# A change to a kernel

A Trainium2 kernel in raw Bass. Each change is traced through the code before it is run; then its result is given, and at the end why.

## The inputs

From the reference program:

~~~python
D_MODEL = 2048
BATCH = 1
SEQ = 256
DEPTH = 1
GRID_W = 64
CTX_LEN = 256
N_MIXERS = 3
N_LAYERS_A = (DEPTH + 2) // N_MIXERS
N_LAYERS_B = (DEPTH + 1) // N_MIXERS
N_LAYERS_C = DEPTH // N_MIXERS
NORM_EPS = 1e-6
ROPE_THETA = 10000.0
SSM_D_INNER = 2 * D_MODEL
SSM_HEAD_DIM = 64
SSM_HEADS = SSM_D_INNER // SSM_HEAD_DIM
SSM_STATE = 128
SSM_GROUPS = 8
SSM_CONV = 3
SSM_CHUNK = 128
SSM_CONV_DIM = SSM_D_INNER + 2 * SSM_GROUPS * SSM_STATE
SSM_IN_DIM = SSM_D_INNER + SSM_CONV_DIM + 2 * SSM_HEADS
HEAD_DIM = 128
WIN_HEADS = D_MODEL // HEAD_DIM
WIN_KV_HEADS = 4
WINDOW = 128
BLOCK = 128
DIFF_HEADS = D_MODEL // (2 * HEAD_DIM)
MOE_GROUPS = 4
MOE_EXPERTS_PER_GROUP = 8
MOE_EXPERTS = MOE_GROUPS * MOE_EXPERTS_PER_GROUP
MOE_TOP_K = 2
MOE_D_FF = D_MODEL // 4
MOE_BLOCK = 128
F32 = jnp.float32
kernel_name = "hybrid_ssd_swa_diffattn_hmoe_dit"
~~~

The reference program's inputs, by name, type and shape:

~~~text
x: float32 [1, 256, 2048]
c: float32 [1, 2048]
ctx: float32 [1, 256, 2048]
c_ctx: float32 [2048]
ada_w: float32 [1, 2048, 12288]
ada_b: float32 [1, 12288]
norm_g: float32 [1, 2, 2048]
ssm_w_in: float32 [1, 2048, 10368]
ssm_conv_w: float32 [1, 3, 6144]
ssm_conv_b: float32 [1, 6144]
ssm_a_log: float32 [1, 2, 64]
ssm_dt_bias: float32 [1, 2, 64]
ssm_d: float32 [1, 64]
ssm_norm_g: float32 [1, 4096]
ssm_w_out: float32 [1, 4096, 2048]
win_w_qkv: float32 [0, 2048, 3072]
win_q_g: float32 [0, 128]
win_k_g: float32 [0, 128]
win_sinks: float32 [0, 16]
win_w_out: float32 [0, 2048, 2048]
diff_w_qkv: float32 [0, 2048, 6144]
diff_q_g: float32 [0, 128]
diff_k_g: float32 [0, 128]
diff_lam: float32 [0, 4, 128]
diff_subln_g: float32 [0, 256]
diff_w_out: float32 [0, 2048, 2048]
moe_w_group: float32 [1, 2048, 4]
moe_b_group: float32 [1, 4]
moe_w_expert: float32 [1, 2048, 32]
moe_b_expert: float32 [1, 32]
moe_w_gate: float32 [1, 32, 2048, 512]
moe_w_up: float32 [1, 32, 2048, 512]
moe_w_down: float32 [1, 32, 512, 2048]
~~~

## The kernel

This version passes the check below. Parts that the changes do not touch are left out, as marked.

~~~python
from contextlib import ExitStack
import numpy as np
import concourse.bass as bass
from concourse import mybir
F32 = mybir.dt.float32
F32R = mybir.dt.float32r
I32 = mybir.dt.int32
U32 = mybir.dt.uint32
ALU = mybir.AluOpType
ACT = mybir.ActivationFunctionType
AX_X = mybir.AxisListType.X
P = 128
# ... lines 13 to 30 left out
SLOTS = 64
def build(nc, t):
    D = t["x"].shape[2]
    L = t["x"].shape[1]
    LC = t["ctx"].shape[1]
    T = L + LC
    KC = D // P
    TT = L // P
    DI = t["ssm_norm_g"].shape[1]
    IC = DI // P
    HEADS = t["ssm_d"].shape[1]
# ... lines 42 to 47 left out
    FF = t["moe_w_gate"].shape[3]
    FC = FF // P
    ROWS = 2 * L
    RPAD = ROWS + SLOTS
# ... lines 52 to 73 left out
    QW = KC // 2
    NQ = 2
    DW = FC // 2
    NT = 2 * NQ + DW
# ... lines 78 to 93 left out
    with ExitStack() as ctx:
        def sb(name, shape, dt=F32):
            return ctx.enter_context(nc.sbuf_tensor(name, shape, dt))
        def sem(name):
            return ctx.enter_context(nc.semaphore(name))
        ident = sb("ident", [P, P])
        ones = sb("ones", [P, P])
        tri_up = sb("tri_up", [P, P])
        tri_lo = sb("tri_lo", [P, P])
# ... lines 103 to 129 left out
        def at(name, kb, shape, dt=F32):
            size = int(np.prod(shape[1:])) * 4
            assert kb * KB + size <= ARENA, name
            return nc.alloc_sbuf_tensor_at(name, shape, dt, offset=base + int(kb * KB))
# ... lines 134 to 167 left out
        yh = at("yh", 32, [P, IC, L], F32R)
        yl = at("yl", 0, [P, IC, L], F32R)
        ysq = at("ysq", 152, [P, 2, L])
        a2c = arow[:, 0:ADA2]
        a2row = arow[0:ADA2, P:2 * P]
        gate_b = at("gate_b", 164, [P, D])
        shift_c, scale_c = a2c[:, KC:2 * KC], a2c[:, 2 * KC:3 * KC]
        scale_p = at("scale_p", 190.75, [P, KC])
        shift_p = at("shift_p", 190.875, [P, KC])
        rprod = at("rprod", 161, [P, KC, NG + NE])
        rsum = at("rsum", 163.5, [P, NG + NE])
        rstdB = at("rstdB", 191, [P, TT, P])
        rrow = at("rrow", 44, [P, ROWS])
        x1 = at("x1", 136, [P, TT, D])
        xg2 = at("xg2", 120, [P, TT, D])
        sqr1 = at("sqr1", 154, [P, 1536])
        x1T = at("x1T", 172, [P, KC, L])
        rw = at("rw", 188, [P, KC, NG + NE])
        rbias = at("rbias", 190.5, [P, NG + NE])
        iota_r = at("iota_r", 194, [P, RPAD])
        strict = at("strict", 193, [P, P])
        iota_e = at("iota_e", 51, [P, NE])
        iota_g = at("iota_g", 51.25, [P, NE])
        rt = at("rt", 48, [P, TT, 11, NE])
        pick = at("pick", 186, [P, TT, 3, NE])
        rs = at("rs", 184, [P, 16, NE])
        ridx = at("ridx", 187, [P, TT, 2, 8], U32)
        onehot = at("onehot", 32, [P, TT, ROWS], F32R)
        x1h = [at(f"x1h{i}", kb, [P, D], F32R) for i, kb in enumerate((36, 120))]
        x1l = at("x1l", 16, [P, TT, D], F32R)
        tokdiag = at("tokdiag", 36, [P, TT, 4, P])
        tokrow = at("tokrow", 40, [P, 4, L])
        xgT = at("xgT", 52, [P, KC, RPAD])
        wt = [at(f"wt{j}", kb, [P, 2 * D]) for j, kb in enumerate((88, 104, 152, 168, 120, 0))]
        osb = at("osb", 16, [P, 2, 512])
        gate5_h = at("gate5_h", 24, [P, 2, 512])
        xe = at("xe", 44, [P, KC, SLOTS])
        gsb = at("gsb", 28, [P, FF])
        gTb = at("gTb", 184, [P, L])
        wpair = at("wpair", 185, [P, 2, L])
        slot = at("slot", 193.5, [P, P])
# ... lines 209 to 217 stand in the diff
        cum_d = nc.dram_tensor("cum_d", (P, L), F32, kind="Internal").ap()
        yh_d = nc.dram_tensor("yh_d", (DI, L), F32, kind="Internal").ap()
        yl_d = nc.dram_tensor("yl_d", (DI, L), F32, kind="Internal").ap()
        mod_d = nc.dram_tensor("mod_d", (ADA2, P), F32, kind="Internal").ap()
        s_pack = sem("s_pack")
        s_small = sem("s_small")
        s_x = [sem(f"s_xin{i}") for i in range(2)]
        s_fr = [sem(f"s_fr{i}") for i in range(6)]
        s_const = sem("s_const")
        s_raw = [sem(f"s_raw{i}") for i in range(RAW)]
        s_ptr = sem("s_ptr")
        s_cvec = sem("s_cvec")
        s_ssq = sem("s_ssq")
        s_mean = sem("s_mean")
        s_rms = sem("s_rms")
        s_rstd = sem("s_rstd")
        s_xn = sem("s_xn")
        s_xt = sem("s_xt")
        s_xteV = sem("s_xteV")
        s_xteA = sem("s_xteA")
        s_ada = [sem(f"s_adaq{i}") for i in range(4)]
        s_bT = sem("s_bT")
        s_h = sem("s_h")
        s_hh = sem("s_hh")
        s_hl = sem("s_hl")
        s_hi = sem("s_hi")
        s_lo = sem("s_lo")
        s_win = sem("s_win")
        s_wh = sem("s_wh")
        s_kfree = sem("s_kfree")
        s_drain = sem("s_drain")
        s_cvA = sem("s_cvA")
        s_cvB = sem("s_cvB")
        s_th = sem("s_th")
        s_prod = sem("s_prod")
        s_T = sem("s_T")
        s_Tev = sem("s_Tev")
        s_dx = sem("s_dx")
        s_dtx = sem("s_dtx")
        s_dabs = sem("s_dabs")
        s_dexp = sem("s_dexp")
# ... lines 259 to 285 left out
        s_xTV = sem("s_xTV")
        s_x1h = sem("s_x1h")
        s_x1l = sem("s_x1l")
        s_xgM = sem("s_xgM")
        s_yout = sem("s_yout")
        s_yst = [sem(f"s_yst{i}") for i in range(2)]
        s_a1e = sem("s_a1e")
        s_a1T = sem("s_a1T")
        s_azero = sem("s_azero")
        s_asum = sem("s_asum")
        s_aadd = sem("s_aadd")
        s_ads = sem("s_ads")
        s_yld = [sem(f"s_yld{i}") for i in range(GROUPS)]
        s_ysq = sem("s_ysq")
        s_yss = sem("s_yss")
        s_yt = sem("s_yt")
        s_ysum = sem("s_ysum")
        s_a2 = sem("s_a2")
        s_a2T = sem("s_a2T")
        s_a2r = sem("s_a2r")
        s_mod = sem("s_mod")
        s_modb = sem("s_modb")
        s_xres = sem("s_xres")
        s_x1a = sem("s_x1a")
        s_x1 = sem("s_x1")
        s_logit = sem("s_logit")
        s_gmax = sem("s_gmax")
        s_gexp = sem("s_gexp")
        s_ediff = sem("s_ediff")
        s_eexp = sem("s_eexp")
        s_pick = sem("s_pick")
        s_rank = sem("s_rank")
        s_tabc = sem("s_tabc")
        s_tabr = sem("s_tabr")
        s_place = sem("s_place")
        s_rwl = sem("s_rwl")
        s_iota = sem("s_iota")
        s_xg = sem("s_xg")
        s_xgA = sem("s_xgA")
        s_tab = sem("s_tab")
        s_v = sem("s_v")
# ... lines 327 to 332 stand in the diff
        s_gs = sem("s_gs")
        s_hd = sem("s_hd")
        s_dn = [sem(f"s_dn{h}") for h in range(2)]
        s_diag = sem("s_diag")
        s_tbl = sem("s_tbl")
        s_osb = sem("s_osb")
        s_gTb = sem("s_gTb")
        s_cm = [sem(f"s_cm{h}") for h in range(2)]
        s_acc2 = sem("s_acc2")
        s_g5 = sem("s_g5")
        s_out = [sem(f"s_out{i}") for i in range(2)]
        block = ctx.enter_context(nc.Block())
        def a_view(slot):
            return raw[:, slot, :].rearrange("p (k n) -> p k n", k=4)
        def w_view(ring, slot):
            return ring[:, slot, :].rearrange("p (k n) -> p k n", k=KC)
        def front_tile(pos):
            j = FSLOT[pos]
            return raw[:, j, :] if j < RAW else fr[j - RAW][:, :]
        def front_sem(pos):
            j = FSLOT[pos]
            return s_raw[j] if j < RAW else s_fr[j - RAW]
        def raw_of(pos):
            return pos % RAW
        def raw_count(idx3, pos):
            return 16 * (idx3 + pos // RAW + 1)
        POS = {x: i for i, x in enumerate(LOADS)}
        def group_raw(g):
            return PRE // RAW + (len(LOADS) // RAW) * g
        @block.sync
        def _(sp):
            def front_load(pos):
                if pos == DT_POS:
                    src = w_in[:, :, DT0:DT0 + P]
                    dst = front_tile(pos).rearrange("p (k n) -> p k n", k=KC)
                else:
                    a = pos - (pos > DT_POS)
                    src = ada_tile(A1_ORDER[a // 4], a % 4)
                    dst = front_tile(pos).rearrange("p (k n) -> p k n", k=4)
                sp.dma_start(dst, src).then_inc(front_sem(pos), 16)
            def front_free(pos):
# ... lines 374 to 390 left out
            def slot_free(g, pos, first):
                if pos >= RAW:
                    (kind, n), bg = LOADS[pos - RAW], g
                elif not first:
# ... lines 395 to 402 left out
            def group_loads(g, first=False):
                for pos, (kind, n) in enumerate(LOADS):
                    if first and pos == 0:
                        continue
                    slot_free(g, pos, first)
# ... lines 408 to 414 left out
            group_loads(0, first=True)
# ... lines 416 to 423 left out
            for i, (nb, q) in enumerate(OTILES):
# ... lines 425 to 447 left out
                if i == OLAST[1] + 2:
                    sp.dma_start(x1[:, :, :], t["x"][0].rearrange("(t p) d -> p t d", p=P)).then_inc(s_xres, 16)
# ... lines 450 to 454 left out
            def up_gate(e, j):
                src, q = (w_gate, w_up)[j % 2], j // 2
                sp.dma_start(wt[j][:, :].rearrange("p (c n) -> p c n", c=QW),
                             src[e, :, QW * q:QW * q + QW, :].rearrange("o p c n -> (o p) c n")).then_inc(s_wt[j], 16)
            def down(e, w):
                sp.dma_start(wt[2 * NQ + w][:, :].rearrange("p (f n) -> p f n", f=2),
                             w_down[e, :, 2 * w:2 * w + 2, :].rearrange("o p f n -> (o p) f n")).then_inc(s_wt[2 * NQ + w], 16)
            sp.wait_ge(s_win, M_END)
            for j in range(2 * NQ):
# ... lines 464 to 473 left out
            for h in range(2):
                sp.dma_start(gate5_h[SLOTS * h:SLOTS * h + SLOTS, :, :],
                             mod_d[3 * KC:4 * KC, :].rearrange("(c h a) p -> h c (a p)", c=2, h=2)[h].partition_broadcast(SLOTS)).then_inc(s_g5, 16)
# ... lines 477 to 479 left out
            with sp.Fori(1, nrun) as r:
                e = sp.value_load(itab[0:1, bass.ds(r, 1)], min_val=0, max_val=NE - 1)
                last = sp.value_load(itab[0:1, bass.ds(r + 3 * TAB, 1)], min_val=0, max_val=TAB)
                for j in range(2 * NQ):
                    sp.wait_ge(s_gu[j % 2], last * NQ + (j // 2 + 1))
                    up_gate(bass.ds(e, 1), j)
                for w in range(DW):
                    for h in range(2):
                        sp.wait_ge(s_dn[h], last * FC + (2 * w + 2))
                    down(bass.ds(e, 1), w)
            for q in range(4 * TT):
                nb, tt = q % 4, q // 4
                sp.wait_ge(s_acc2, nblk * (4 * TT) + (4 + q + 1))
                sp.dma_start(t["out"][0, tt * P:(tt + 1) * P, nb * 512:nb * 512 + 512], x1[:, tt, nb * 512:nb * 512 + 512]).then_inc(s_out[q % 2], 16)
# ... lines 494 to 496 left out
        def _(pool):
            pool.memset(ident[:, :], 0.0).then_inc(s_const, 1)
# ... lines 499 to 502 left out
            pool.affine_select(out=ident[:, :], in_=ident[:, :], compare_op=ALU.not_equal, fill=1.0, base=0,
# ... lines 504 to 506 left out
            pool.affine_select(out=tri_lo[:, :], in_=ones[:, :], compare_op=ALU.is_ge, fill=0.0, base=0,
# ... lines 508 to 510 left out
            for i in range(2):
                rows = slice(HEADS * i, HEADS * (i + 1))
                pool.dma_start(cum_d[rows, :], dtw[rows, 6, 0:L]).then_inc(s_yst[i], 16)
# ... lines 514 to 570 left out
            pool.tensor_tensor(x1l[:, 1, :], x1[:, 1, :], x1h[1][:, :].bitcast(F32), ALU.subtract).then_inc(s_x1l, 1)
            pool.memset(xgT[:, :, ROWS:RPAD], 0.0).then_inc(s_iota, 1)
        @block.scalar
        def _(act):
# ... lines 575 to 600 left out
            for tt in (0, 2):
                act.activation(xrows[:, tt, :], xrows[:, tt, :], ACT.Copy, scale=rstd[:, tt:tt + 1]).then_inc(s_xn, 1)
            for k in range(1, KC, 2):
                act.wait_ge(s_xt, k + 1)
                act.activation(xnT[:, k, :], banks[k % 2][:, :], ACT.Copy).then_inc(s_xteA, 1)
            def round_rows(j):
                for k in range(4 * j, 4 * j + 4):
                    act.wait_ge(s_h, 2 * k + 2)
                    act.activation(hTh[:, k, :], xnT[:, k, :], ACT.Copy).then_inc(s_hh, 1)
            def conv_hi(g, n):
# ... lines 611 to 615 left out
                act.activation(whi[:, (n + 1) % 2, :], raw[:, raw_of(pos), :], ACT.Copy).then_inc(s_hi, 1)
# ... lines 617 to 619 left out
            act.activation(whi[:, 0, :], front_tile(DT_POS), ACT.Copy).then_inc(s_hi, 1)
# ... lines 621 to 652 left out
            def out_hi(i):
# ... lines 654 to 658 left out
                for j in range(4):
                    last = act.activation(whi[:, m % 2, 512 * j:512 * j + 512], raw[:, raw_of(OUT0 + i), 512 * j:512 * j + 512], ACT.Copy,
                                          scale=ngcol[:, 4 * q + j:4 * q + j + 1])
                last.then_inc(s_hi, 1)
            def turn_store(g, n):
                i = TURN_AT[n]
                act.wait_ge(s_T, NTURN * g + (i + 1))
                if n == 0:
                    act.activation(btok[:, :, :], TURN[:, 0:2 * P].rearrange("p (t n) -> p t n", t=2), ACT.Copy).then_inc(s_Tev, 1)
                else:
                    c = CHUNKS[n][1]
                    act.activation(xtok[:, :, P * c:P * c + P], TURN[:, :].rearrange("p (t n) -> p t n", t=4), ACT.Copy).then_inc(s_Tev, 1)
# ... lines 671 to 679 left out
            def steps(g, w, ssd):
                s = g - 1
                for n in range(NCH):
# ... lines 683 to 711 left out
                    if ssd and n == 2:
                        act.wait_ge(s_st, s + 1)
                        act.activation(st[:, 0, :], STK[0][:, :], ACT.Copy)
                        act.activation(st[:, 1, :], STK[1][:, :], ACT.Copy).then_inc(s_stev, 1)
                    if w and n in (2, 4, 7):
                        turn_store(g, {2: 0, 4: 2, 7: 5}[n])
            steps(0, True, False)
            with act.Fori(1, GROUPS - 1) as g:
                steps(g, True, True)
            steps(GROUPS - 1, True, True)
            steps(GROUPS, False, True)
            def square(c0, c1, out, count):
                for tt in range(TT):
                    act.wait_ge(s_x1, count + (tt if c0 else 0))
                    act.wait_ge(s_ssq, 4 + tt + (2 if c0 else 0))
                    act.activation(sqr1[:, 0:c1 - c0], x1[:, tt, c0:c1], ACT.Square, accum_out=ssq[:, out + tt:out + tt + 1]).then_inc(s_ssq, 1)
            for i in range(NCH + 1, NOT):
                out_hi(i)
                if i == OLAST[2] + 2:
                    act.wait_ge(s_mean, 2)
                    act.activation(rms[:, 4:6], ssq[:, 0:2], ACT.Sqrt).then_inc(s_rms, 1)
            for nb in range(3):
                for h in range(2):
                    act.wait_ge(s_xT, 2 * nb + h + 1)
                    act.activation(x1T[:, 4 * nb + 2 * h:4 * nb + 2 * h + 2, :], banks[2 * nb + h][:, :].rearrange("p (k t) -> p k t", k=2),
                                   ACT.Copy).then_inc(s_xTA, 1)
            square(0, 1536, 2, 6)
            square(1536, 2048, 6, 7)
            act.wait_ge(s_mean, 4)
            act.activation(rms[:, 6:8], ssq[:, 4:6], ACT.Sqrt).then_inc(s_rms, 1)
            for tt in range(TT):
                act.activation(x1h[1 - tt][:, :], x1[:, 1 - tt, :], ACT.Copy).then_inc(s_x1h, 1)
            for tt in range(TT):
                act.wait_ge(s_gmax, tt + 1)
                act.activation(rt[:, tt, 3, 0:NG], rt[:, tt, 0, 0:NG], ACT.Exp, bias=rt[:, tt, 2, 8:9],
                               accum_out=rt[:, tt, 3, 8:9]).then_inc(s_gexp, 1)
            for tt in range(TT):
                act.wait_ge(s_ediff, tt + 1)
                act.activation(rt[:, tt, 3, 10:11], rt[:, tt, 3, 9:10], ACT.Exp).then_inc(s_eexp, 1)
            for k in range(KC):
                act.wait_ge(s_xgM, k + 2)
                act.activation(xgT[:, k, 0:ROWS], xgT[:, k, 0:ROWS], ACT.Identity, bias=shift_p[:, k:k + 1]).then_inc(s_xgA, 1)
# ... lines 754 to 765 stand in the diff
        @block.vector
        def _(dve):
            chained = [0]
            def ch(ins):
                chained[0] += 1
                ins.then_inc(s_v, 1)
                dve.wait_ge(s_v, chained[0])
            dve.wait_ge(s_ptr, 1)
            ch(dve.tensor_copy(packs[:, :, :].rearrange("p a b -> p (a b)"), banks[3][:, 0:3 * P]))
            dve.tensor_scalar(tapc[:, 0:2, :], packs[:, 1, 0:96].rearrange("p (a b) -> p a b", a=2), 0.5, None, ALU.mult)
            dve.tensor_scalar(tapc[:, 2:4, :], packs[:, 2, 0:96].rearrange("p (a b) -> p a b", a=2), 0.5, None, ALU.mult)
            dve.tensor_scalar(cvec[:, :, :], packs[:, 0, 96:128].rearrange("p (s k) -> p k s", s=2), 0.5, None,
                              ALU.mult).then_inc(s_cvec, 1)
            dve.wait_ge(s_cvec, 2)
            ch(dve.scalar_tensor_tensor(cvec[:, :, :], cth[:, :, :], 1.0, cvec[:, :, :], ALU.add, ALU.mult))
            dve.wait_ge(s_const, 7)
            dve.tensor_copy(cpad[:, :, 0:2], cvec[:, :, :]).then_inc(s_cvec, 1)
            dve.tensor_reduce(sel[:, :], ident[:, :].rearrange("p (i s) -> p s i", s=32)[:, 0:2, :], AX_X, ALU.add).then_inc(s_cvec, 1)
            dve.wait_ge(s_small, 48)
            for h in range(2):
                dve.tensor_copy(dcol[64 * h:64 * h + 64, :], drow[64 * h:64 * h + 64, h:HEADS:2])
            dve.wait_ge(s_ssq, 4)
            dve.tensor_scalar(ssq[:, 4:8], ssq[:, 0:4], 1.0 / D, EPS, ALU.mult, ALU.add).then_inc(s_mean, 1)
            dve.wait_ge(s_rms, 1)
            dve.reciprocal(rstd[:, 0:4], rms[:, 0:4]).then_inc(s_rstd, 1)
            dve.wait_ge(s_rstd, 1)
            for tt in (1, 3):
                dve.tensor_scalar(xrows[:, tt, :], xrows[:, tt, :], rstd[:, tt:tt + 1], None, ALU.mult).then_inc(s_xn, 1)
            def ada_rows(n):
                blk = A1_ORDER[n]
                for i in range(4):
                    dve.wait_ge(s_ada[i], 4 * n + 4)
                if n >= 2:
                    dve.wait_ge(s_a1T, n - 1)
                dve.tensor_copy(a1rows[:, n % 2, :], banks[5 + n % 2][:, :]).then_inc(s_a1e, 1)
            def modulated(j):
                lo_a, hi_a = 4 * j, KC + 4 * j
                dve.wait_ge(s_a1T, 2 * j + 2)
                for a in (lo_a, hi_a):
                    ch(dve.tensor_tensor(adac[:, a:a + 4, :], ADAK[:, 2 * a:2 * a + 8].rearrange("p (a s) -> p a s", s=2),
                                         adab[:, a:a + 4].unsqueeze(2).broadcast_to([P, 4, 2]), ALU.add))
# ... lines 807 to 831 left out
            def out_lo(i):
# ... lines 833 to 836 left out
                for j in range(4):
                    cols = slice(512 * j, 512 * j + 512)
                    last = dve.scalar_tensor_tensor(wlo[:, m % 2, cols], raw[:, raw_of(OUT0 + i), cols], ngcol[:, 4 * q + j:4 * q + j + 1],
                                                    whi[:, m % 2, cols].bitcast(F32), ALU.mult, ALU.subtract)
# ... lines 841 to 929 left out
            def masked(g):
# ... lines 931 to 935 left out
                dve.tensor_tensor(cbm[:, 1, 0:P], c0[:, 0:P], tri_lo[:, :], ALU.mult)
                dve.tensor_copy(cbm[:, 1, P:2 * P], c1[:, 0:P])
                dve.tensor_tensor(cbm[:, 1, 2 * P:WC], c1[:, P:L], tri_lo[:, :], ALU.mult).then_inc(s_cbm, 1)
            def drain(g, n):
                kind = CHUNKS[n][0]
                slot, bank = n % 2, banks[(n + 1) % 2]
                if kind == "z":
                    dve.wait_ge(s_win, NCH * g + (n + 2))
                    dve.wait_ge(s_prod, NCH * g + (n - 1))
                    dve.tensor_scalar(cv[:, slot, 0:L], bank[:, 0:L], 0.5, None, ALU.mult).then_inc(s_drain, 1)
# ... lines 946 to 948 left out
                u = bank[:, 0:q * L].rearrange("p (q t) -> p q t", q=q)
# ... lines 950 to 1068 left out
                        ada_columns(g, 1)
                    if ssd and w and n == 1:
                        weights(s, 0)
                    if w and n == 1:
                        conv_lo(g, 3)
                    if w and not ssd and n == 0:
                        ada_sum(g, 0)
                    if w and n in ADA_AFTER:
                        ada_sum(g, ADA_AFTER[n])
            def ada_sum(g, j):
                pos = POS[("a", j)]
                dve.wait_ge(s_raw[raw_of(pos)], raw_count(group_raw(g), pos))
                tile = a_view(raw_of(pos))
                if j % 4 == 0 and not (isinstance(g, int) and g == 0 and j == 0):
                    dve.wait_ge(s_asum, 2 * g + j // 4)
                for i in range(4):
                    column = cvec[:, 4 * (j % 4) + i, 0:1]
                    if j % 4 == 0 and i == 0:
                        dve.tensor_scalar(arow[:, :], tile[:, i, :], column, None, ALU.mult).then_inc(s_aadd, 1)
                    else:
                        dve.wait_ge(s_aadd, NADD * g + (4 * j + i))
                        dve.scalar_tensor_tensor(arow[:, :], tile[:, i, :], column, arow[:, :], ALU.mult, ALU.add).then_inc(s_aadd, 1)
            def ada_columns(g, j):
                dve.wait_ge(s_asum, 2 * g + (j + 1))
                col = packs[:, 0, bass.ds(GROUPS * g + (ADA1 + 4 * j), 4)]
                dve.tensor_tensor(col, ADAC[:, 8 * j:8 * j + 8:2], col, ALU.add).then_inc(s_ads, 1)
            dve.wait_ge(s_const, 6)
            steps(0, True, False)
            with dve.Fori(1, GROUPS - 1) as g:
                steps(g, True, True)
            steps(GROUPS - 1, True, True)
            steps(GROUPS, False, True)
            def leave(nb):
                dve.wait_ge(s_win, M_OUT + OLAST[nb] + 1)
                for tt in range(TT):
                    dve.tensor_tensor(xg2[:, tt, 512 * nb:512 * nb + 512], banks[2 * nb + tt][:, :], gate_b[:, 512 * nb:512 * nb + 512],
                                      ALU.mult).then_inc(s_x1a, 1)
            def residual(nb):
                cols = slice(512 * nb, 512 * nb + 512)
                dve.wait_ge(s_x1a, 2 * nb + 2)
                for tt in range(TT):
# ... lines 1110 to 1115 stand in the diff
                dve.tensor_tensor(rw[:, :, :], rw[:, :, :], scale_c.unsqueeze(2).broadcast_to([P, KC, NG + NE]), ALU.mult).then_inc(s_rprep, 1)
            for i in range(NCH, NOT):
                out_lo(i)
                if i == OLAST[0] + 2:
                    dve.wait_ge(s_modb, 48)
                for nb in range(3):
                    if i == OLAST[nb] + 2:
                        leave(nb)
                if i == OLAST[1] + 7:
                    routing_weights()
                if i == OLAST[2] + 2:
                    dve.wait_ge(s_yt, 1)
                    dve.tensor_scalar(ssq[:, 0:2], banks[0][:, 0:2], 1.0 / DI, EPS, ALU.mult, ALU.add).then_inc(s_mean, 1)
                    dve.wait_ge(s_yt, 2)
                    dve.tensor_tensor(rbias[:, :], rbias[:, :], banks[1][:, 0:NG + NE], ALU.add).then_inc(s_rprep, 1)
                if i == OLAST[2] + 3:
                    dve.wait_ge(s_rms, 2)
                    dve.reciprocal(rstd[:, 4:6], rms[:, 4:6]).then_inc(s_rstd, 1)
                    dve.wait_ge(s_rstd, 2)
                    dve.wait_ge(s_xres, 16)
                if OLAST[2] + 3 <= i < OLAST[2] + 6:
                    residual(i - OLAST[2] - 3)
            leave(3)
            residual(3)
            for h in range(2):
                dve.wait_ge(s_xT, 7 + h)
                dve.tensor_copy(x1T[:, 12 + 2 * h:14 + 2 * h, :], banks[h][:, :].rearrange("p (k t) -> p k t", k=2)).then_inc(s_xTV, 1)
            dve.wait_ge(s_ssq, 8)
            dve.tensor_tensor(ssq[:, 4:6], ssq[:, 2:4], ssq[:, 6:8], ALU.add).then_inc(s_mean, 1)
            dve.wait_ge(s_mean, 3)
            dve.tensor_scalar(ssq[:, 4:6], ssq[:, 4:6], 1.0 / D, EPS, ALU.mult, ALU.add).then_inc(s_mean, 1)
            dve.wait_ge(s_rms, 3)
            dve.reciprocal(rstd[:, 6:8], rms[:, 6:8]).then_inc(s_rstd, 1)
            dve.wait_ge(s_rstd, 3)
            for tt in range(TT):
                dve.tensor_scalar(rstdB[:, tt, :], ones[:, :], rstd[:, 6 + tt:7 + tt], None, ALU.mult).then_inc(s_rstd, 1)
            def inc(ins):
                chained[0] += 1
                ins.then_inc(s_v, 1)
            def done():
                dve.wait_ge(s_v, chained[0])
# ... lines 1157 to 1209 left out
            dve.tensor_tensor(x1l[:, 0, :], x1[:, 0, :], x1h[0][:, :].bitcast(F32), ALU.subtract).then_inc(s_x1l, 1)
# ... lines 1211 to 1232 left out
            for q in range(1, L // SLOTS):
                ch(dve.scalar_tensor_tensor(rs[:, NB, :], rs[:, CNT, :], float(q * SLOTS), rs[:, NB, :], ALU.is_gt, ALU.add))
# ... lines 1235 to 1242 left out
            inc(dve.scalar_tensor_tensor(rs[:, OFF, :], rs[:, BBEG, :], -float(SLOTS), rs[:, START, :], ALU.mult, ALU.add))
# ... lines 1244 to 1261 left out
            ch(dve.scalar_tensor_tensor(rs[:, COL, 1:2], pidx[:, 0:1], float(SLOTS), rs[:, COL, 3:4], ALU.mult, ALU.add))
            ch(dve.tensor_scalar(rs[:, COL, 1:2], rs[:, COL, 1:2], float(ROWS), None, ALU.min))
            dve.tensor_copy(rs[:, COL, 2:3], rs[:, BEND, NE - 1:NE]).then_inc(s_tabc, 1)
            dve.wait_ge(s_xg, 1)
            dve.tensor_copy(rrow[:, :], banks[1][:, :]).then_inc(s_xgM, 1)
            dve.wait_ge(s_xgM, 1)
            for k in range(KC):
                dve.wait_ge(s_xg, k + 2)
                dve.scalar_tensor_tensor(xgT[:, k, 0:ROWS], banks[4 + k % 4][:, :], scale_p[:, k:k + 1], rrow[:, :],
                                         ALU.mult, ALU.mult).then_inc(s_xgM, 1)
                if k == 11:
                    dve.wait_ge(s_tabr, 1)
                    dve.tensor_copy(itab[0:1, :], banks[3][0:1, 0:6 * TAB]).then_inc(s_tab, 1)
            for tt in range(TT):
                dve.wait_ge(s_gexp, tt + 1)
                dve.wait_ge(s_eexp, tt + 1)
                r = rt[:, tt, 3, 10:11]
                ch(dve.scalar_tensor_tensor(rt[:, tt, 10, 0:1], r, 1.0, rt[:, tt, 3, 8:9], ALU.add, ALU.mult))
                ch(dve.reciprocal(rt[:, tt, 10, 1:2], rt[:, tt, 10, 0:1]))
                ch(dve.tensor_tensor(rt[:, tt, 10, 2:3], rt[:, tt, 10, 1:2], r, ALU.mult))
            dve.wait_ge(s_xgA, KC)
            dve.wait_ge(s_iota, 5)
            dve.wait_ge(s_tab, 1)
            nblk = dve.value_load(itab[0:1, 2 * TAB:2 * TAB + 1], min_val=2, max_val=TAB)
            def rows_of(start):
                dve.tensor_copy(xe[:, :, :], xgT[:, :, bass.ds(start, SLOTS)]).then_inc(s_xe, 1)
            for tt in range(TT):
                for i, v in enumerate((rt[:, tt, 6, 8:9], rt[:, tt, 6, 9:10], rt[:, tt, 10, 1:2], rt[:, tt, 10, 2:3])):
                    ch(dve.tensor_scalar(tokdiag[:, tt, i, :], ident[:, :], v, None, ALU.mult))
            ch(dve.tensor_scalar(blkdiag[:, 0, :], ident[:, :], rs[:, COL, 1:2], None, ALU.mult))
            dve.tensor_scalar(blkdiag[:, 1, :], ident[:, :], rs[:, COL, 4:5], None, ALU.mult).then_inc(s_diag, 1)
            ch(dve.tensor_scalar(pslot[:, 0:1], pidx[:, 0:1], float(SLOTS), None, ALU.is_ge))
            ch(dve.scalar_tensor_tensor(pslot[:, 1:2], pslot[:, 0:1], -float(SLOTS), pidx[:, 0:1], ALU.mult, ALU.add))
            def tables():
                dve.wait_ge(s_tbl, 1)
                for tt in range(TT):
                    ch(dve.tensor_copy(tokrow[:, :, P * tt:P * tt + P], banks[(1, 3)[tt]][:, :].rearrange("p (i n) -> p i n", i=4)))
                ch(dve.tensor_scalar(slot[:, :], banks[6][:, 0:P], pslot[:, 1:2], None, ALU.add))
                ch(dve.tensor_tensor(wpair[:, 0, 0:P], slot[:, :], banks[6][:, P:2 * P], ALU.is_lt))
                ch(dve.scalar_tensor_tensor(slot[:, :], slot[:, :], 1.0, wpair[:, 0, 0:P], ALU.add, ALU.mult))
                ch(dve.tensor_scalar(slot[:, :], slot[:, :], -1.0, None, ALU.add))
            def add_rows(b, tt):
# ... lines 1304 to 1320 stand in the diff
                    add_rows(b, 1)
                for h in range(2):
                    dve.wait_ge(s_gu[h], b * NQ + NQ)
                rows_of(after)
                dve.scalar_tensor_tensor(wpair[:, :, :], tokrow[:, 0:2, :], slot[:, bass.ds(b, 1)], tokrow[:, 2:4, :],
                                         ALU.is_equal, ALU.mult).then_inc(s_gTb, 1)
                dve.wait_ge(s_gTb, 2 * b + 1)
                dve.tensor_tensor(gTb[:, :], wpair[:, 0, :], wpair[:, 1, :], ALU.add).then_inc(s_gTb, 1)
                for h in range(2):
                    dve.wait_ge(s_dn[h], b * FC + FC)
                if first:
                    dve.wait_ge(s_g5, 32)
                for c in range(2):
                    dve.tensor_tensor(osb[:, c, :], banks[4 + c][:, :], gate5_h[:, c, :], ALU.mult).then_inc(s_osb, 1)
            dve.sem_inc(s_acc2, 12)
            expert(0)
            with dve.Fori(1, nblk) as b:
                expert(b)
            add_rows(nblk, 0)
            add_rows(nblk, 1)
        @block.tensor
        def _(pe):
            pe.wait_ge(s_const, 6)
            pe.wait_ge(s_pack, 16 * SMALL)
            for i in range(3):
                last = pe.transpose(banks[3][:, P * i:P * i + P], prow[:, i, :], ident[:, :])
            last.then_inc(s_ptr, 1)
            def ada_block(n):
                if n >= 2:
                    pe.wait_ge(s_a1e, n - 1)
                for q in range(4):
                    a = 4 * n + q
                    pos = a + (a >= DT_POS)
                    pe.wait_ge(front_sem(pos), 16 * (FNTH[pos] + 1))
                    for i in range(4):
                        k = 4 * q + i
                        pe.matmul(banks[5 + n % 2][32 * i:32 * i + 32, :], cpad[:, k, :], front_tile(pos)[:, 512 * i:512 * i + 512],
                                  start=(q == 0), stop=(q == 3), tile_position=(0, 32 * i)).then_inc(s_ada[i], 1)
            def ada_turn(n):
                blk = A1_ORDER[n]
                pe.wait_ge(s_a1e, n + 1)
# ... lines 1362 to 1382 left out
            for k in range(KC):
                if k >= 2:
                    pe.wait_ge(s_xteV if k % 2 == 0 else s_xteA, k // 2)
                for tt in range(4):
                    last = pe.transpose(banks[k % 2][:, P * tt:P * tt + P], xrows[:, tt, P * k:P * k + P], ident[:, :])
# ... lines 1388 to 1407 left out
            def project(bank, slot, width, inc, m):
                final = isinstance(m, int) and m == M_OUT - 1
                wh, wl = w_view(whi, slot), w_view(wlo, slot)
                for k in range(KC):
                    pe.matmul(bank[:, 0:width], wh[:, k, :], hTh[:, k, 0:width], start=(k == 0), stop=False)
                    last = pe.matmul(bank[:, 0:width], wh[:, k, :], hTl[:, k, 0:width], start=False, stop=False)
# ... lines 1414 to 1417 left out
                for k in range(KC):
                    last = pe.matmul(bank[:, 0:width], wl[:, k, :], hTh[:, k, 0:width], start=False, stop=(k == KC - 1))
# ... lines 1420 to 1422 left out
            def dt_turn():
                pe.wait_ge(s_dec, 1)
                for i, (q, a) in enumerate(((4, 0), (4, P), (6, 0), (6, P))):
                    pe.transpose(banks[4][:, P * i:P * i + P], dtw[:, q, a:a + P], ident[:, :])
                for i in range(2):
                    last = pe.transpose(banks[5][:, P * i:P * i + P], dtw[:, 7, P * i:P * i + P], ident[:, :])
                last.then_inc(s_dtT, 1)
            def turn(g, n):
# ... lines 1431 to 1438 left out
                for q, a in tiles:
                    last = pe.transpose(TURN[:, P * q:P * q + P], slx[:, n % 2, a:a + P], ident[:, :])
# ... lines 1441 to 1509 left out
            def steps(g, w, ssd):
                s = g - 1
                for n in range(NCH):
# ... lines 1513 to 1516 left out
                    if not w and n == 2:
                        pe.wait_ge(s_a2, 2)
                        pe.transpose(ADAK[0:ADA2, 0:P], a2c, ident[:, :]).then_inc(s_a2T, 1)
# ... lines 1520 to 1547 left out
            def turn_x1(nb, bank):
                for h in range(2):
                    for i in range(2):
                        k = 4 * nb + 2 * h + i
                        for tt in range(TT):
                            last = pe.transpose(banks[bank + h][:, L * i + P * tt:L * i + P * tt + P], x1[:, tt, P * k:P * k + P], ident[:, :])
# ... lines 1554 to 1579 left out
            pe.wait_ge(s_rprep, 2)
            logits(0, 6)
            pe.wait_ge(s_x1, 8)
            turn_x1(3, 0)
            logits(6, 12)
            pe.wait_ge(s_xTV, 2)
            logits(12, KC)
            def keep_running(count):
                for _ in range(count):
                    pe.matmul(banks[0][:, :], ident[:, :], x1[:, 0, 0:512], start=True, stop=True)
            keep_running(7)
            pe.wait_ge(s_pick, TT)
            pe.wait_ge(s_iota, 4)
            for tt in range(TT):
                pe.matmul(banks[2][:, 0:NE], ones[:, :], pick[:, tt, 2, :], start=(tt == 0), stop=(tt == 1))
            pe.matmul(banks[2][:, NE:2 * NE], strict[:, :], pick[:, 0, 2, :], start=True, stop=True)
            pe.matmul(banks[2][:, 2 * NE:3 * NE], ones[:, :], pick[:, 0, 2, :], start=True, stop=False)
            pe.matmul(banks[2][:, 2 * NE:3 * NE], strict[:, :], pick[:, 1, 2, :], start=False, stop=True).then_inc(s_rank, 1)
            keep_running(4)
            pe.wait_ge(s_place, TT)
            pe.wait_ge(s_rstd, 3 + TT)
            for tt in range(TT):
                last = pe.matmul(banks[1][:, :], rstdB[:, tt, :], onehot[:, tt, :].bitcast(F32), start=(tt == 0), stop=(tt == TT - 1))
            last.then_inc(s_xg, 1)
            pe.wait_ge(s_x1l, TT)
            for k in range(KC):
                if k >= 4:
                    pe.wait_ge(s_xgM, k - 2)
                for tt in range(TT):
                    pe.matmul(banks[4 + k % 4][:, :], x1h[tt][:, k:D:KC], onehot[:, tt, :], start=(tt == 0), stop=False)
                    last = pe.matmul(banks[4 + k % 4][:, :], x1l[:, tt, k:D:KC], onehot[:, tt, :], start=False, stop=(tt == TT - 1))
                last.then_inc(s_xg, 1)
                if k == 7:
                    pe.wait_ge(s_tabc, 1)
                    for i, col in enumerate((0, 1, 2, 5, 6, 7)):
                        last = pe.matmul(banks[3][0:1, TAB * i:TAB * i + TAB], rs[:, 7, col:col + 1], ident[:, 0:TAB], start=True, stop=True)
                    last.then_inc(s_tabr, 1)
            pe.wait_ge(s_tab, 1)
            nblk = pe.value_load(itab[0:1, 2 * TAB:2 * TAB + 1], min_val=2, max_val=TAB)
            def combine(b, tt):
                pe.wait_ge(s_gTb, b * 2)
# ... lines 1621 to 1629 stand in the diff
                    run = 0
                    pe.wait_ge(s_xgA, KC)
                    rows = xgT[:, :, 0:SLOTS]
                else:
# ... lines 1634 to 1649 stand in the diff
                        pe.matmul(banks[(1, 3)[tt]][:, :], ones[:, :], tokdiag[:, tt, :, :].rearrange("p i n -> p (i n)"), start=True, stop=True)
# ... lines 1651 to 1660 stand in the diff
                if not first:
                    pe.wait_ge(s_osb, b * 2)
                for f in range(FC):
                    pe.wait_ge(s_wt[2 * NQ + f // 2], run * 16 + 16)
                    for nb in range(4):
                        h = nb % 2
                        last = pe.matmul(banks[4 + nb // 2][SLOTS * h:SLOTS * h + SLOTS, :], hdn[:, f, :], wt[2 * NQ + f // 2][:, D * (f % 2) + 512 * nb:D * (f % 2) + 512 * nb + 512],
                                         start=(f == 0), stop=(f == FC - 1))
                        if nb >= 2:
                            last.then_inc(s_dn[h], 1)
            for h in range(2):
                pe.sem_inc(s_cm[h], 2 * TT)
            expert(0)
            with pe.Fori(1, nblk) as b:
                expert(b)
            for tt in range(TT):
                combine(nblk, tt)
_USED = ["x", "c", "ctx", "c_ctx", "ada_w", "ada_b", "norm_g", "ssm_w_in", "ssm_conv_w", "ssm_conv_b", "ssm_a_log",
         "ssm_dt_bias", "ssm_d", "ssm_norm_g", "ssm_w_out", "moe_w_group", "moe_b_group", "moe_w_expert", "moe_b_expert",
         "moe_w_gate", "moe_w_up", "moe_w_down"]
def kernel(**inputs):
    import numpy as _np
    import concourse.bacc as _bacc
    from concourse import mybir as _mybir
    from concourse.bass_utils import run_bass_kernel_spmd as _run
    nc = _bacc.Bacc("TRN2", target_bir_lowering=False, num_devices=1)
    arrays, t = {}, {}
    for name in _USED:
        a = _np.ascontiguousarray(inputs[name])
        arrays[f"in_{name}"] = a
        t[name] = nc.dram_tensor(f"in_{name}", a.shape, _mybir.dt.from_np(a.dtype), kind="ExternalInput").ap()
    shape = _np.shape(inputs["x"])
    t["out"] = nc.dram_tensor("out_0", shape, _mybir.dt.float32, kind="ExternalOutput").ap()
    build(nc, t)
    r = _run(nc, [arrays], core_ids=[0])
    return r.results[0]["out_0"]
~~~

## The check

Each version is built for the chip and then run in the instruction-level simulator with its race detector on. The run must end, and the outputs must be finite and agree with the reference within bounds. A version can fail by a data race, a semaphore race, a deadlock, NaN or inf, wrong values, a read of memory that it has not written, or a refusal by the build. The simulator fills memory that was never written with NaN and refuses most reads of bytes that still belong to an earlier tile.

## Change 1, to the kernel above

~~~diff
--- before.py
+++ after.py
@@ -209,9 +209,11 @@
         itab = at("itab", 188, [1, 6 * TAB], I32)
         hdn = at("hdn", 190, [P, FC, SLOTS])
         blkdiag = at("blkdiag", 191, [P, 2, P])
-        gtanh = at("gtanh", 191, [P, FC, SLOTS])
+        gtanh = at("gtanh", 194, [P, FC, SLOTS])
+        twin = tri_lo[:, 0:SLOTS]
         gsil = at("gsil", 192, [P, FC, SLOTS])
         banks = [ctx.enter_context(nc.psum_tensor(f"bank{i}", [P, 512], F32)) for i in range(8)]
+        GATE_UP, TURNED, SUMS = (banks[0], banks[7]), (banks[0], banks[2]), (banks[1], banks[3], banks[6])
         TURN, CBK, STK = banks[3], banks[4], [banks[5], banks[4]]
         ADAK = banks[2]
         ADAC = banks[2][:, 0:16]
@@ -327,6 +329,7 @@
         s_wt = [sem(f"s_wt{j}") for j in range(NT)]
         s_gu = [sem(f"s_gu{h}") for h in range(2)]
         s_xe = sem("s_xe")
+        s_twin = sem("s_twin")
         s_gc = sem("s_gc")
         s_gt = sem("s_gt")
         s_th2 = sem("s_th2")
@@ -754,12 +757,14 @@
             act.wait_ge(s_tab, 1)
             nblk = act.value_load(itab[0:1, 2 * TAB:2 * TAB + 1], min_val=2, max_val=TAB)
             def expert(b):
-                for h in range(2):
-                    act.wait_ge(s_gu[h], b * NQ + NQ)
-                act.activation(gsb[:, :], banks[0][:, :], ACT.Copy).then_inc(s_gc, 1)
-                act.wait_ge(s_gt, b + 1)
-                act.activation(gtanh[:, :, :], banks[2][:, :].rearrange("p (f h n) -> p f h n", f=FC, h=2)[:, :, 0, :],
+                act.wait_ge(s_gu[0], b * NQ + NQ)
+                act.activation(gsb[:, :], GATE_UP[0][:, :], ACT.Copy).then_inc(s_gc, 1)
+                act.wait_ge(s_gt, 2 * b + 1)
+                act.activation(gtanh[:, :, :], TURNED[0][:, 0:FC * SLOTS].rearrange("p (f n) -> p f n", f=FC),
                                ACT.Tanh, scale=0.5).then_inc(s_th2, 1)
+                act.wait_ge(s_gu[1], b * NQ + NQ)
+                act.activation(gsb[:, :], GATE_UP[1][:, :], ACT.Copy).then_inc(s_gc, 1)
+                act.wait_ge(s_gt, 2 * b + 2)
             expert(0)
             with act.Fori(1, nblk) as b:
                 expert(b)
@@ -1110,6 +1115,7 @@
                     dve.scalar_tensor_tensor(x1[:, tt, cols], xg2[:, tt, cols], rstd[:, 4 + tt:5 + tt], x1[:, tt, cols],
                                              ALU.mult, ALU.add).then_inc(s_x1, 1)
             def routing_weights():
+                dve.tensor_tensor(twin, ident[:, 0:SLOTS], ident[:, SLOTS:P], ALU.add).then_inc(s_twin, 1)
                 dve.wait_ge(s_rwl, 64)
                 ch(dve.tensor_tensor(rprod[:, :, :], rw[:, :, :], shift_c.unsqueeze(2).broadcast_to([P, KC, NG + NE]), ALU.mult))
                 dve.tensor_reduce(rsum[:, :], rprod[:, :, :].rearrange("p k n -> p n k"), AX_X, ALU.add).then_inc(s_rprep, 1)
@@ -1304,17 +1310,18 @@
                 for nb in range(4):
                     cols = slice(512 * nb, 512 * nb + 512)
                     dve.wait_ge(s_cm[nb % 2], b * (2 * TT) + (2 * tt + nb // 2 + 1))
-                    dve.tensor_tensor(x1[:, tt, cols], x1[:, tt, cols], banks[(1, 3, 6, 7)[nb]][:, :], ALU.add).then_inc(s_acc2, 1)
+                    dve.tensor_tensor(x1[:, tt, cols], x1[:, tt, cols], SUMS[(4 * tt + nb) % 3][:, :], ALU.add).then_inc(s_acc2, 1)
             def expert(b):
-                both = banks[2][:, :].rearrange("p (f h n) -> p f h n", f=FC, h=2)
+                gate, up = (bank[:, 0:FC * SLOTS].rearrange("p (f n) -> p f n", f=FC) for bank in TURNED)
                 first = isinstance(b, int)
                 after = dve.value_load(itab[0:1, bass.ds(b + (TAB + 1), 1)], min_val=0, max_val=ROWS)
+                dve.wait_ge(s_th2, b + 1)
+                dve.scalar_tensor_tensor(gsil[:, :, :], gtanh[:, :, :], 1.0, gate, ALU.add, ALU.mult).then_inc(s_gs, 1)
                 if not first:
                     add_rows(b, 0)
-                dve.wait_ge(s_th2, b + 1)
-                dve.scalar_tensor_tensor(gsil[:, :, :], gtanh[:, :, :], 1.0, both[:, :, 0, :], ALU.add, ALU.mult).then_inc(s_gs, 1)
                 dve.wait_ge(s_gs, b + 1)
-                dve.scalar_tensor_tensor(hdn[:, :, :], gsil[:, :, :], 0.5, both[:, :, 1, :], ALU.mult, ALU.mult).then_inc(s_hd, 1)
+                dve.wait_ge(s_gt, 2 * b + 2)
+                dve.scalar_tensor_tensor(hdn[:, :, :], gsil[:, :, :], 0.5, up, ALU.mult, ALU.mult).then_inc(s_hd, 1)
                 if first:
                     tables()
                 else:
@@ -1621,9 +1628,14 @@
                 pe.wait_ge(s_osb, b * 2)
                 for nb in range(4):
                     rows = slice(SLOTS * (nb % 2), SLOTS * (nb % 2) + SLOTS)
-                    pe.wait_ge(s_acc2, b * (4 * TT) + (4 * tt + nb + 1))
-                    pe.matmul(banks[(1, 3, 6, 7)[nb]][:, :], gTb[rows, P * tt:P * tt + P], osb[rows, nb // 2, :],
+                    pe.wait_ge(s_acc2, b * (4 * TT) + (4 + max(0, 4 * tt + nb - 2)))
+                    pe.matmul(SUMS[(4 * tt + nb) % 3][:, :], gTb[rows, P * tt:P * tt + P], osb[rows, nb // 2, :],
                               start=True, stop=True).then_inc(s_cm[nb % 2], 1)
+            def turned(b, h):
+                pe.wait_ge(s_gc, 2 * b + h + 1)
+                for f in range(FC):
+                    last = pe.matmul(TURNED[h][:, SLOTS * f:SLOTS * f + SLOTS], gsb[:, P * f:P * f + P], twin, start=True, stop=True)
+                last.then_inc(s_gt, 1)
             def expert(b):
                 first = isinstance(b, int)
                 if first:
@@ -1634,16 +1646,19 @@
                     run = pe.value_load(itab[0:1, bass.ds(b + 4 * TAB, 1)], min_val=0, max_val=NE - 1)
                     pe.wait_ge(s_xe, b)
                     rows = xe
-                for q in range(NQ):
-                    pe.wait_ge(s_wt[2 * q], run * 16 + 16)
-                    pe.wait_ge(s_wt[2 * q + 1], run * 16 + 16)
+                for j in range(2 * NQ):
+                    q, h = j // 2, j % 2
+                    pe.wait_ge(s_wt[j], run * 16 + 16)
                     for i in range(QW):
                         k = QW * q + i
-                        for h in range(2):
-                            last = pe.matmul(banks[0][SLOTS * h:SLOTS * h + SLOTS, :], rows[:, k, :], wt[2 * q + h][:, FF * i:FF * i + FF],
-                                             start=(k == 0), stop=(k == KC - 1))
-                            if i == QW - 1:
-                                last.then_inc(s_gu[h], 1)
+                        c = k % 2
+                        last = pe.matmul(GATE_UP[h][SLOTS * c:SLOTS * c + SLOTS, :], rows[:, k, :], wt[j][:, FF * i:FF * i + FF],
+                                         start=(k < 2), stop=(k >= KC - 2))
+                        if j == 2 * NQ - 1 and i == QW // 2 - 1:
+                            if first:
+                                pe.wait_ge(s_twin, 1)
+                            turned(b, 0)
+                    last.then_inc(s_gu[h], 1)
                 if first:
                     pe.wait_ge(s_diag, 1)
                     for tt in range(TT):
@@ -1651,10 +1666,7 @@
                     pe.matmul(banks[6][:, 0:2 * P], ones[:, :], blkdiag[:, :, :].rearrange("p i n -> p (i n)"), start=True, stop=True).then_inc(s_tbl, 1)
                 else:
                     combine(b, 0)
-                pe.wait_ge(s_gc, b + 1)
-                for f in range(FC):
-                    last = pe.transpose(banks[2][:, P * f:P * f + P], gsb[:, P * f:P * f + P], ident[:, :])
-                last.then_inc(s_gt, 1)
+                turned(b, 1)
                 if not first:
                     combine(b, 1)
                 pe.wait_ge(s_hd, b + 1)
~~~

### Trace

1. The hunks, in order.
 - Buffers: `gtanh` moves from 191 to 194 KB. `twin` names `tri_lo[:, 0:64]`. `GATE_UP` is banks 0 and 7, `TURNED` banks 0 and 2, `SUMS` banks 1, 3, 6.
 - One semaphore, `s_twin`, is added.
 - Scalar `expert`: gate copy, tanh, up copy, with two `s_gc` increments per block and `s_gt` waits 2b+1 and 2b+2.
 - Vector: `twin` is built in `routing_weights`; `add_rows` reads `SUMS`; gsil moves ahead of `add_rows(b, 0)`; hdn waits for `s_gt`.
 - Tensor: `combine` uses three banks and new `s_acc2` thresholds; `turned` is new; gate and up go to separate banks, with even k in partitions 0-63 and odd k in 64-127; `s_gu[h]` is incremented once per weight tile j.
 - Tensor: the transposes of `gsb` become `turned(b, 1)`.

2. Does `gtanh` at 194 KB meet live bytes? FC = 4, so it is 4·64·4 = 1024 bytes, 194 to 195 KB. `iota_r` starts there, with 576·4 bytes. `slot` ends at 194. The tanh follows `turned(0, 0)`, and PE has earlier passed `pe.wait_ge(s_place, TT)` and `s_tabc`, after the one-hot and block-table work that can use `iota_r`. Some readers are left out, but no printed later line names it. Leaving 191 also keeps tanh off `blkdiag`, which PE now reads after the tanh can start.

3. Is `twin` right and written in time? It is `ident[:, 0:64] + ident[:, 64:128]`, so twin[p, n] = 1 where p mod 64 = n. Both inputs start at partition 0 in SBUF. The printed `tri_lo` readers are in `masked`, earlier on the Vector queue. Vector passed `dve.wait_ge(s_const, 7)` first. PE waits `s_twin` ≥ 1 before the first `turned`. Readers in omitted lines cannot be checked.

4. Arithmetic. `turned` yields out[m, n] = gsb[n, 128f+m] + gsb[n+64, 128f+m], the even-k sum plus the odd-k sum, transposed. Four outputs of 64 columns fill 256 columns, which the tanh, gate and up views read. Each is one start/stop matmul, so clearing the bank's bits harms nothing. In `GATE_UP`, k=0 and k=1 start different quadrants of the bank, and k=14 and k=15 stop them. Values are right, and each Vector instruction has one PSUM tensor input.

5. Bank 0 is both gate sum and turned gate. Block 0: j=0 and j=2 finish gate, `s_gu[0]` = 2, Scalar copies, `s_gc` = 1. PE is in j=3 on bank 7, and after i=3 waits `s_gc` ≥ 1, then overwrites bank 0. `s_gt` = 1 lets tanh read; `s_th2` lets gsil read. The next block's j=0 comes after `pe.wait_ge(s_hd, b + 1)`, and hdn waited for `s_gs`. Closed.

6. Banks 7 and 2. Before block 0, bank 7 held the k=15 product of `xgT`. `act.wait_ge(s_xgM, k + 2)` for k=15 precedes `s_xgA` = 16, which PE awaits. In later blocks PE has waited `s_gc` ≥ 2b+2, so the up copy of bank 7 is over. Bank 2 is read by hdn, and `s_hd` covers that read before the next `turned(b, 1)`.

7. `gsb` is overwritten by the up copy only after `s_gt` ≥ 2b+1, and by the next gate copy after 2b+2. `gtanh` is rewritten after `turned(b, 0)`, which follows the earlier block's `s_hd`. `hdn` is rewritten after both `s_dn` waits. All close.

8. `SUMS` by hand. `dve.sem_inc(s_acc2, 12)` gives the base. For b=1, threshold 12 + max(0, i-2): i=0,1,2 pass at 12; i=3 reuses bank 1 and needs 13, add 0; i=7 reuses bank 3 and needs 17, add 4. For b=2 the base is 20, all eight adds of block 1. The final trip follows the same sums: after adds 0 to q the count is 8·nblk+4+q+1, which is the output DMA's wait. Reuse of a bank by the opposite row tile is separated by an add.

9. Deadlock? For b≥1 PE runs `turned(b, 0)`, the rest of j=3, `combine(b, 0)`, `turned(b, 1)`, `combine(b, 1)`. Vector runs gsil, four adds, hdn, four adds. `combine` i=3 needs add 0, which needs gsil, which needs `turned(b, 0)`, already issued. hdn needs `s_gt` = 2b+2, after i=3. i=7 needs add 4, after hdn, whose `s_gt` came earlier. In block 0 `s_diag` precedes `expert(0)` on Vector. No cycle.

10. Counts. `s_gu[0]` rises at j=0 and 2, `s_gu[1]` at j=1 and 3: NQ per block, matching the sync engine's `last * NQ + (j // 2 + 1)`. Each `wt[j]` has only that j as reader.

11. What does one `s_gu[h]` increment cover? Formerly each bank half h was written by one column tile, and that tile's last matmul incremented `s_gu[h]`; Scalar waited for both. Now `SLOTS * c` puts even k on column tile 0 and odd k on column tile 64, and `last` is always odd: i=7, k=7 or 15, c=1. The last writer of partitions 0-63, k=14, carries no increment. Scalar then reads all 128 partitions with `act.activation(gsb[:, :], GATE_UP[0][:, :], ACT.Copy)` after `act.wait_ge(s_gu[0], ...)` alone.

12. Is k=14 ordered with that read? The Trainium skill's TensorE page says matmuls complete in program order, even over concurrent tiles, so one increment on the last is sound on the chip. A detector keeping one order for PE would close this. Yet the printed code signs every array tile separately: `s_ada[i]` per column strip, each awaited; `s_dn[h]` per column half, with bank 4's nb=0,1 covered only by the same half's nb=2,3; and `s_cm[nb % 2]` per row half. No printed place lets one tile's increment stand for another's writes. If the detector orders PE work only within a tile, the gate copy of rows 0-63 is unordered with k=14. So are the up copy, `rows_of(after)` overwriting `xe`, and the reload of `wt[j]`. The skill does not say what the detector assumes.

13. Weighing. Values, bank reuse, counts and deadlock all close. One place stays doubtful: the single increment from the odd column tile for a bank that two column tiles fill. It could be met at the gate copy of block 0, as a data race. Chip ordering argues for a pass; the consistent per-tile signing, costly if needless, argues that the check tracks tiles separately. The forecast leans narrowly to the race.

Verdict before the run: it fails with a data race (chance of passing: 44 in 100).

### Result

The version passed the check. It also gave the right result on a Trainium2 chip.

## Why change 1 passed

A near version failed with a data race:

~~~text
PsumBankConflict: PSUM bank conflict (core 0): PE WRITE(bank2) and the earlier DVE READ(bank2) both use PSUM bank 2, partitions 0-31, and nothing orders them: the earlier instruction is DVE instruction #1521 and engine PE is only synchronized with DVE instructions through #1518.
[cut]
~~~

From that version to this one:

~~~diff
--- before.py
+++ after.py
@@ -214,5 +214,5 @@
         gsil = at("gsil", 192, [P, FC, SLOTS])
         banks = [ctx.enter_context(nc.psum_tensor(f"bank{i}", [P, 512], F32)) for i in range(8)]
-        GATE_UP, SUMS = (banks[0], banks[7]), (banks[1], banks[3], banks[6])
+        GATE_UP, TURNED, SUMS = (banks[0], banks[7]), (banks[0], banks[2]), (banks[1], banks[3], banks[6])
         TURN, CBK, STK = banks[3], banks[4], [banks[5], banks[4]]
         ADAK = banks[2]
@@ -761,5 +761,5 @@
                 act.activation(gsb[:, :], GATE_UP[0][:, :], ACT.Copy).then_inc(s_gc, 1)
                 act.wait_ge(s_gt, 2 * b + 1)
-                act.activation(gtanh[:, :, :], banks[2][:, 0:FC * SLOTS].rearrange("p (f n) -> p f n", f=FC),
+                act.activation(gtanh[:, :, :], TURNED[0][:, 0:FC * SLOTS].rearrange("p (f n) -> p f n", f=FC),
                                ACT.Tanh, scale=0.5).then_inc(s_th2, 1)
                 act.wait_ge(s_gu[1], b * NQ + NQ)
@@ -1313,14 +1313,14 @@
                     dve.tensor_tensor(x1[:, tt, cols], x1[:, tt, cols], SUMS[(4 * tt + nb) % 3][:, :], ALU.add).then_inc(s_acc2, 1)
             def expert(b):
-                both = banks[2][:, :].rearrange("p (h f n) -> p h f n", h=2, f=FC)
+                gate, up = (bank[:, 0:FC * SLOTS].rearrange("p (f n) -> p f n", f=FC) for bank in TURNED)
                 first = isinstance(b, int)
                 after = dve.value_load(itab[0:1, bass.ds(b + (TAB + 1), 1)], min_val=0, max_val=ROWS)
                 dve.wait_ge(s_th2, b + 1)
-                dve.scalar_tensor_tensor(gsil[:, :, :], gtanh[:, :, :], 1.0, both[:, 0, :, :], ALU.add, ALU.mult).then_inc(s_gs, 1)
+                dve.scalar_tensor_tensor(gsil[:, :, :], gtanh[:, :, :], 1.0, gate, ALU.add, ALU.mult).then_inc(s_gs, 1)
                 if not first:
                     add_rows(b, 0)
                 dve.wait_ge(s_gs, b + 1)
                 dve.wait_ge(s_gt, 2 * b + 2)
-                dve.scalar_tensor_tensor(hdn[:, :, :], gsil[:, :, :], 0.5, both[:, 1, :, :], ALU.mult, ALU.mult).then_inc(s_hd, 1)
+                dve.scalar_tensor_tensor(hdn[:, :, :], gsil[:, :, :], 0.5, up, ALU.mult, ALU.mult).then_inc(s_hd, 1)
                 if first:
                     tables()
@@ -1635,6 +1635,5 @@
                 pe.wait_ge(s_gc, 2 * b + h + 1)
                 for f in range(FC):
-                    at_f = SLOTS * (FC * h + f)
-                    last = pe.matmul(banks[2][:, at_f:at_f + SLOTS], gsb[:, P * f:P * f + P], twin, start=True, stop=True)
+                    last = pe.matmul(TURNED[h][:, SLOTS * f:SLOTS * f + SLOTS], gsb[:, P * f:P * f + P], twin, start=True, stop=True)
                 last.then_inc(s_gt, 1)
             def expert(b):
~~~

The easiest place to break is the second turn. In block 0, PE issues `turned(b, 1)` after waits on `s_diag`, which precedes gsil on Vector, and on `s_gc`, which Scalar raises. Neither waits for Vector's gsil, released only by `s_th2`. So gsil may still be reading the turned gate.

`TURNED = (banks[0], banks[2])` makes this harmless: gsil reads bank 0 and `turned(b, 1)` writes bank 2. Bank 0 is rewritten only by the next block's gate matmuls, after `pe.wait_ge(s_hd, b + 1)`, and hdn follows `dve.wait_ge(s_gs, b + 1)`. The same `s_hd` wait guards hdn's read of bank 2.

The near version put both halves in bank 2, at different columns. Its message names a PE write and an earlier DVE read of bank 2 that nothing orders; the pair is likely `turned(0, 1)` and gsil. In later blocks, `combine(b, 0)` waits at i=3 for add 0, which follows gsil on Vector. The deciding rule, from the message and the Trainium skill's PSUM page, is that separation goes by bank and quadrant, not by column.

For the two column tiles of one gate or up bank, the skill's TensorE page decides: matmuls complete in program order, so the last increment covers both.

The trace in hindsight. Step 11 read the code rightly; steps 12 and 13 went wrong in the weight they gave it. Step 12 quoted the right rule, that matmuls complete in program order, and then set it aside: "No printed place lets one tile's increment stand for another's writes." It assumed that separate increments in `s_ada[i]`, `s_dn[h]` and `s_cm` reveal a need. They do not prove one. The TensorE page says outright that a single increment on the last matmul is sound for concurrent tiles, which covers k=14 under k=15's `last.then_inc(s_gu[h], 1)`, and the run agrees.

Steps 5 and 6 gave the right banks and the right `s_hd` guard, but never asked whether `turned(b, 1)` waits for gsil. Tracing block 0 there would have shown that it does not, and that only the split of `TURNED` protects the read.

Step 8 omitted the first reuse of banks 1, 3 and 6 after `tables()`. It closes by `pe.wait_ge(s_gTb, b * 2)`, since Vector raises `s_gTb` after `tables()`.

To carry over. When a matmul result is split so that one part is read while PE writes the other, check that the parts lie in different PSUM banks or quadrants, or that the write waits for the reader, starting with the first block where fewer waits stand between. For column tiles sharing a bank, one increment on the last matmul covers the earlier ones.
